# A change to a kernel

A Trainium2 kernel in Tile. Each change is traced through the code before it is run; then its result is given, and at the end why.

## The inputs

From the reference program:

~~~python
D_MODEL = 1024
BATCH = 1
SEQ = 128
DEPTH = 1
DEC_BATCH = 1
DEC_SEQ = 512
PAST_LEN = 128
GRID_W = 64
N_FOURIER_GROUPS = 4
FOURIER_GROUP_W = 128
D_FOURIER = N_FOURIER_GROUPS * FOURIER_GROUP_W
N_HEADS = 4
DK_HEAD = 128
DV_HEAD = 256
DK_TOT = N_HEADS * DK_HEAD
DV_TOT = N_HEADS * DV_HEAD
GATE_RANK = 16
GATE_TEMP = 16.0
CHUNK = 32
D_FF = 2816
N_MOD = 9
RMS_EPS = 1e-6
POS_BASE = 10000.0
IN_COLS = D_FOURIER + 2 * DK_TOT + 2 * DV_TOT + 2 * GATE_RANK + 2 * D_MODEL
kernel_name = "hybrid_fnet_gla_macaron_dit_step"
_drawn_inputs = setup_inputs
def setup_inputs(seed: int = 0) -> dict:
    key = jax.random.key(seed)
    ks = jax.random.split(key, 32)
    L, D = DEPTH, D_MODEL
    def nrm(k, shape, scale):
        return jax.random.normal(k, shape, jnp.float32) * scale
    def gain(k, shape):
        return 1.0 + 0.02 * jax.random.normal(k, shape, jnp.float32)
    st_shape = (DEC_BATCH, L, N_HEADS, DK_HEAD, DV_HEAD)
    return {
        "x_prompt": nrm(ks[0], (BATCH, SEQ, D), 1.0),
        "x_sample": nrm(ks[1], (DEC_BATCH, DEC_SEQ, D), 1.0),
        "state_gla_fwd": nrm(ks[2], st_shape, 1.0),
        "state_gla_bwd": nrm(ks[3], st_shape, 1.0),
        "c": nrm(ks[4], (DEC_BATCH, D), 1.0),
        "c_ctx": nrm(ks[5], (D,), 1.0),
        "w_ada": nrm(ks[6], (L, D, N_MOD * D), D ** -0.5),
        "b_ada": nrm(ks[7], (L, N_MOD * D), 0.02),
        "norm_ffn1": gain(ks[8], (L, D)),
        "w_ffn1_gate": nrm(ks[9], (L, D, D_FF), D ** -0.5),
        "w_ffn1_up": nrm(ks[10], (L, D, D_FF), D ** -0.5),
        "w_ffn1_down": nrm(ks[11], (L, D_FF, D), D_FF ** -0.5),
        "norm_mix": gain(ks[12], (L, D)),
        "w_in": nrm(ks[13], (L, D, IN_COLS), D ** -0.5),
        "w_alpha_fwd": nrm(ks[14], (L, GATE_RANK, DK_TOT), GATE_RANK ** -0.5),
        "b_alpha_fwd": nrm(ks[15], (L, DK_TOT), 0.1),
        "w_alpha_bwd": nrm(ks[16], (L, GATE_RANK, DK_TOT), GATE_RANK ** -0.5),
        "b_alpha_bwd": nrm(ks[17], (L, DK_TOT), 0.1),
        "gla_norm": gain(ks[18], (L, DV_TOT)),
        "w_proj_fourier": nrm(ks[19], (L, D_FOURIER, D), D_FOURIER ** -0.5),
        "w_proj_gla": nrm(ks[20], (L, DV_TOT, D), DV_TOT ** -0.5),
        "w_out": nrm(ks[21], (L, D, D), D ** -0.5),
        "norm_ffn2": gain(ks[22], (L, D)),
        "w_ffn2_gate": nrm(ks[23], (L, D, D_FF), D ** -0.5),
        "w_ffn2_up": nrm(ks[24], (L, D, D_FF), D ** -0.5),
        "w_ffn2_down": nrm(ks[25], (L, D_FF, D), D_FF ** -0.5),
        "final_norm": gain(ks[26], (D,)),
    }
def setup_inputs(seed=0):
    import zlib
    import numpy as np
    out = dict(_drawn_inputs(seed))
    spreads = {}
    factors = {'state_gla_fwd': 58.955,
     'state_gla_bwd': 49.054,
     'norm_ffn1': 6.811,
     'norm_mix': 3.625,
     'gla_norm': 34.552,
     'norm_ffn2': 20.63,
     'final_norm': 7.837,
     'b_alpha_bwd': 2.691}
    for name, (base, spread) in spreads.items():
        noise = np.random.default_rng([zlib.crc32(name.encode()), seed]).standard_normal(out[name].shape)
        drawn = base * np.exp(spread * noise) if base else spread * noise
        out[name] = __import__('jax').numpy.asarray(drawn.astype(out[name].dtype))
    for name, factor in factors.items():
        out[name] = (out[name] * factor).astype(out[name].dtype)
    return out
~~~

## The kernel

This version passes the check below.

~~~python
from contextlib import ExitStack
import concourse.bass as bass
import concourse.tile as tile
from concourse import mybir
from concourse._compat import with_exitstack
F32 = mybir.dt.float32
F32R = mybir.dt.float32r
U32 = mybir.dt.uint32
AF = mybir.ActivationFunctionType
ALU = mybir.AluOpType
P = 128
D = 1024
KD = 8
NL = 512
NC = 128
N = NL + NC
NH = N // 2
TT = N // P
DFF = 2816
H = 4
DV = 256
EPS = 1e-6
C_F, C_Q, C_K, C_V, C_R, C_A, C_G = 0, 512, 1024, 1536, 2560, 3584, 3616
NPAGES = 26
@with_exitstack
def trunk_kernel(ctx: ExitStack, tc: tile.TileContext, I, O):
    nc = tc.nc
    V, S, G, T, SP = nc.vector, nc.scalar, nc.gpsimd, nc.tensor, nc.sync
    const = ctx.enter_context(tc.tile_pool(name="const", bufs=1))
    pgs = ctx.enter_context(tc.tile_pool(name="pgs", bufs=NPAGES))
    wraw = ctx.enter_context(tc.tile_pool(name="wraw", bufs=2))
    wspl = ctx.enter_context(tc.tile_pool(name="wspl", bufs=4))
    small = ctx.enter_context(tc.tile_pool(name="small", bufs=2))
    psmm = ctx.enter_context(tc.tile_pool(name="psmm", bufs=2, space=bass.MemoryType.PSUM))
    pssc = ctx.enter_context(tc.tile_pool(name="pssc", bufs=1, space=bass.MemoryType.PSUM))
    pssm = ctx.enter_context(tc.tile_pool(name="pssm", bufs=2, space=bass.MemoryType.PSUM))
    dpool = ctx.enter_context(tc.tile_pool(name="dpool", bufs=1, space=bass.MemoryType.DRAM))
    uid = [0]
    def page(dt=F32):
        uid[0] += 1
        return pgs.tile([P, 2, N], dt, tag="pg", name=f"pg{uid[0]}")
    def mm_ps():
        uid[0] += 1
        return psmm.tile([P, 2, 512], F32, tag="mm", name=f"mm{uid[0]}")
    def sc_ps():
        uid[0] += 1
        return pssc.tile([P, 2, 512], F32, tag="sc", name=f"sc{uid[0]}")
    def sm_ps():
        uid[0] += 1
        return pssm.tile([P, 512], F32, tag="sm", name=f"sm{uid[0]}")
    def sm_tile(shape, tag, dt=F32):
        uid[0] += 1
        return small.tile(shape, dt, tag=tag, name=f"{tag}{uid[0]}")
    def load(w, r0, nk, c0, cols):
        uid[0] += 1
        raw = wraw.tile([P, 2048], F32, tag="wraw", name=f"wraw{uid[0]}")
        v = raw[:, 0:nk * cols].rearrange("p (k c) -> p k c", k=nk)
        SP.dma_start(out=v, in_=w[r0:r0 + nk * P, c0:c0 + cols].rearrange("(k p) c -> p k c", p=P))
        return v
    def split(hi, lo, src):
        S.activation(out=hi, in_=src, func=AF.Copy)
        V.tensor_tensor(out=lo, in0=src, in1=hi.bitcast(F32), op=ALU.subtract)
    def wsplit(src):
        nk, cols = src.shape[1], src.shape[2]
        uid[0] += 1
        t = wspl.tile([P, 2, 1152], F32R, tag="wspl", name=f"wspl{uid[0]}")
        hi = t[:, 0, 0:nk * cols].rearrange("p (k c) -> p k c", k=nk)
        lo = t[:, 1, 0:nk * cols].rearrange("p (k c) -> p k c", k=nk)
        split(hi, lo, src)
        return hi, lo
    def gemm_part(ps, w, acts, k, hf, nk):
        for ti, (a, b) in enumerate(((0, 0), (0, 1), (1, 0))):
            T.matmul(out=ps[:, hf, 0:NH], lhsT=w[a][:, k, :], rhs=acts[k][:, b, hf * NH:(hf + 1) * NH],
                     start=(k == 0 and ti == 0), stop=(k == nk - 1 and ti == 2))
    def gemm_w(ps, w, acts, hfs=(0, 1)):
        nk = len(acts)
        for k in range(nk):
            for ti, (a, b) in enumerate(((0, 0), (0, 1), (1, 0))):
                for hf in hfs:
                    T.matmul(out=ps[:, hf, 0:NH], lhsT=w[a][:, k, :], rhs=acts[k][:, b, hf * NH:(hf + 1) * NH],
                             start=(k == 0 and ti == 0), stop=(k == nk - 1 and ti == 2))
    def gemm_group(pss, ws, acts, by_half):
        nk = len(acts)
        for hf in range(2) if by_half else (None,):
            for k in range(nk):
                for ps, w in zip(pss, ws):
                    for h in (range(2) if hf is None else (hf,)):
                        gemm_part(ps, w, acts, k, h, nk)
    def ps_flat(ps):
        return ps[:, :, 0:NH]
    def halves(ap):
        return ap.rearrange("p (h n) -> p h n", h=2)
    SEGS = ((0, 0, 0, NH), (0, 1, NH, NL - NH), (1, 1, NL, NC))
    def ps_seg(ps, seg):
        _, hf, c0, n = seg
        o = c0 - hf * NH
        return ps[:, hf, o:o + n]
    def mm3(out, lhs, rhs, start=True, stop=True):
        T.matmul(out=out, lhsT=lhs[0], rhs=rhs[0], start=start, stop=False)
        T.matmul(out=out, lhsT=lhs[0], rhs=rhs[1], start=False, stop=False)
        T.matmul(out=out, lhsT=lhs[1], rhs=rhs[0], start=False, stop=stop)
    ident = const.tile([P, P + 1], F32, name="ident")
    SP.dma_start(out=ident, in_=I["k_id"])
    ones1 = ident[:, P:P + 1]
    ident = ident[:, 0:P]
    vec = page()
    rows = (("c", 8), ("c_ctx", 8), ("b_ada", 72), ("norm_ffn1", 8), ("norm_mix", 8), ("norm_ffn2", 8),
            ("b_alpha_fwd", 4), ("b_alpha_bwd", 4))
    vr = {}
    r = 0
    for name, n in rows:
        src = I[name]
        src = src.rearrange("a (r p) -> (a r) p", p=P) if len(src.shape) == 2 else src.rearrange("(r p) -> r p", p=P)
        SP.dma_start(out=vec[r:r + n, 0, 0:P], in_=src)
        vr[name] = r
        r += n
    ps = sm_ps()
    T.transpose(out=ps[:, 0:r], in_=vec[0:r, 0, 0:P], identity=ident[0:r, 0:r])
    vecT = const.tile([P, 128], F32, name="vecT")
    V.tensor_copy(vecT[:, 0:r], ps[:, 0:r])
    cs = const.tile([P, KD, 32], F32, name="cs")
    V.memset(cs, 0.0)
    S.activation(out=cs[:, :, 0:2].rearrange("p k r -> p r k"),
                 in_=vecT[:, 0:2 * KD].rearrange("p (r k) -> p r k", r=2), func=AF.Silu)
    negh = const.tile([P, 8], F32, name="negh")
    V.memset(negh, -0.5)
    mod = const.tile([P, 9, KD, 2], F32, name="mod")
    def ada(i, t0=0, nt=KD):
        cols = nt * P
        kp = D // cols
        ps = sm_ps()
        for k0 in range(0, KD, kp):
            raw = page().rearrange("p a n -> p (a n)")[:, 0:D].rearrange("p (k c) -> p k c", k=kp)
            SP.dma_start(out=raw, in_=I["w_ada"][k0 * P:(k0 + kp) * P, i * D + t0 * P:i * D + t0 * P + cols]
                         .rearrange("(k p) c -> p k c", p=P))
            for k in range(kp):
                wv = raw[:, k, :].rearrange("p (t j c) -> p j t c", j=4, c=32)
                for j in range(4):
                    T.matmul(out=ps[32 * j:32 * j + 32, 0:nt * 32].rearrange("p (t c) -> p t c", c=32),
                             lhsT=cs[:, k0 + k, :], rhs=wv[:, j],
                             start=(k0 + k == 0), stop=(k0 + k == KD - 1), tile_position=(0, 32 * j))
        tmp = sm_tile([P, KD * 32], "junk")
        V.transpose(out=tmp[:, 0:nt * 32], in_=ps[:, 0:nt * 32])
        c0 = vr["b_ada"] + i * KD + t0
        V.tensor_tensor(out=mod[:, i, t0:t0 + nt, :], in0=tmp[:, 0:nt * 32].rearrange("p (t c) -> p t c", c=32)[:, :, 0:2],
                        in1=vecT[:, c0:c0 + nt].unsqueeze(2).broadcast_to([P, nt, 2]), op=ALU.add)
    gsc = {}
    def make_gsc(stage, norm, t0=0, nt=KD):
        if stage not in gsc:
            gsc[stage] = const.tile([P, KD, 2], F32, name=f"gsc{stage}")
        c0 = vr[norm] + t0
        g = vecT[:, c0:c0 + nt].unsqueeze(2).broadcast_to([P, nt, 2])
        V.scalar_tensor_tensor(out=gsc[stage][:, t0:t0 + nt], in0=mod[:, 3 * stage + 1, t0:t0 + nt], scalar=1.0, in1=g,
                               op0=ALU.add, op1=ALU.mult)
    pos = page()
    posf = pos.rearrange("p a n -> p (a n)")
    SP.dma_start(out=posf[:, 0:4 * 72], in_=I["k_pos"])
    prow = posf[:, 0:32].rearrange("p (t r) -> p t r", t=4)
    pcol = posf[:, 32:32 + 256].rearrange("p (t c) -> p t c", t=4)
    xin = []
    for t in range(TT):
        pg = page()
        xt = pg.rearrange("p a n -> p (a n)")[:, 0:D]
        src = I["x_sample"][0, t * P:(t + 1) * P, :] if t < 4 else I["x_prompt"][0, :, :]
        SP.dma_start(out=xt, in_=src)
        xin.append(xt)
    xpg = [page() for _ in range(4)]
    X = [xpg[k // 2][:, k % 2, :] for k in range(KD)]
    for k in range(KD):
        ps = mm_ps()
        for t in range(TT):
            T.transpose(out=ps[:, t // 4, (t % 4) * P:(t % 4 + 1) * P], in_=xin[t][:, k * P:(k + 1) * P], identity=ident)
        lat = X[k][:, 0:NL].rearrange("p (r c) -> p r c", r=8)
        pe = (prow[:, k, :].unsqueeze(2).broadcast_to([P, 8, 64]) if k < 4
              else pcol[:, k - 4, :].unsqueeze(1).broadcast_to([P, 8, 64]))
        V.tensor_tensor(out=lat, in0=ps[:, 0, :].rearrange("p (r c) -> p r c", r=8), in1=pe, op=ALU.add)
        S.activation(out=X[k][:, NL:N], in_=ps[:, 1, 0:NC], func=AF.Copy)
    GB = 64
    NG = NH // GB
    HSEG = (((0, 0, NH),), ((0, NH, NL), (1, NL, N)))
    class Norm:
        def __init__(self, stage):
            self.stage = stage
            self.acc = page()
            self.hs = []
        def add(self, X, k, hf):
            a, b = hf * NH, (hf + 1) * NH
            if k == 0:
                S.activation(out=self.acc[:, 0, a:b], in_=X[k][:, a:b], func=AF.Square)
            else:
                sq = sm_tile([P, NH], "sqh")
                S.activation(out=sq, in_=X[k][:, a:b], func=AF.Square)
                V.tensor_tensor(out=self.acc[:, 0, a:b], in0=self.acc[:, 0, a:b], in1=sq, op=ALU.add)
        def stats(self, hf):
            a = hf * NH
            ps = sm_ps()
            for g in range(NG):
                T.matmul(out=ps[0:GB, g:g + 1], lhsT=self.acc[:, 0, a + g * GB:a + (g + 1) * GB], rhs=ones1,
                         start=True, stop=True)
            ms = sm_tile([P, 8], "ms")
            V.tensor_scalar(out=ms[0:GB, 0:NG], in0=ps[0:GB, 0:NG], scalar1=1.0 / D, scalar2=EPS,
                            op0=ALU.mult, op1=ALU.add)
            rs = sm_tile([P, 8], "rs")
            G.tensor_tensor(out=rs[0:GB, 0:NG], in0=ms[0:GB, 0:NG], in1=negh[0:GB, 0:NG], op=ALU.pow)
            rbp = page()
            rb = rbp.rearrange("p a n -> p (a n)")[0:GB, 0:NG * P].rearrange("p (g c) -> p g c", g=NG)
            V.tensor_copy(rb, rs[0:GB, 0:NG].unsqueeze(2).broadcast_to([GB, NG, P]))
            self.R = sm_ps()
            for g in range(NG):
                T.matmul(out=self.R[:, g * GB:(g + 1) * GB], lhsT=rb[:, g, :], rhs=ident[0:GB, 0:GB], start=True, stop=True)
        def apply(self, X, hf, ks=range(KD)):
            g, sh = gsc[self.stage], mod[:, 3 * self.stage]
            for k in ks:
                if len(self.hs) <= k:
                    self.hs.append(page(F32R))
                h = self.hs[k]
                t = sm_tile([P, NH], "hn")
                for r, a, b in HSEG[hf]:
                    o = a - hf * NH
                    V.scalar_tensor_tensor(out=t[:, o:o + b - a], in0=X[k][:, a:b], scalar=g[:, k, r:r + 1],
                                           in1=self.R[:, o:o + b - a], op0=ALU.mult, op1=ALU.mult)
                    S.activation(out=h[:, 0, a:b], in_=t[:, o:o + b - a], func=AF.Identity, bias=sh[:, k, r:r + 1])
                for r, a, b in HSEG[hf]:
                    o = a - hf * NH
                    V.scalar_tensor_tensor(out=h[:, 1, a:b], in0=t[:, o:o + b - a], scalar=sh[:, k, r:r + 1],
                                           in1=h[:, 0, a:b].bitcast(F32), op0=ALU.add, op1=ALU.subtract)
    def add_gated(ps, gate, X, k, hf):
        for r, a, b in HSEG[hf]:
            o = a - hf * NH
            V.scalar_tensor_tensor(out=X[k][:, a:b], in0=ps[:, hf, o:o + b - a], scalar=gate[:, k, r:r + 1],
                                   in1=X[k][:, a:b], op0=ALU.mult, op1=ALU.add)
    def halved(wd, r0, acts, gate, X, each, after):
        nk = len(acts)
        for hf in range(2):
            for mp in range(4):
                rd = load(wd, r0, nk, mp * 256, 256)
                for m in range(2):
                    k = 2 * mp + m
                    w = wsplit(rd[:, :, m * P:(m + 1) * P])
                    ps = mm_ps()
                    gemm_w(ps, w, acts, (hf,))
                    add_gated(ps, gate, X, k, hf)
                    each(k, hf)
            after(hf)
    def ffn(hs, wg, wu, wd, gate, X, by_half, each, after, fill=()):
        fill = list(fill)
        def finish(pg, pu, hid):
            g = sm_tile([P, N], "g")
            S.activation(out=halves(g), in_=ps_flat(pg), func=AF.Silu)
            t = sm_tile([P, N], "t")
            V.tensor_tensor(out=halves(t), in0=ps_flat(pu), in1=halves(g), op=ALU.mult)
            h = page(F32R)
            split(h[:, 0, :], h[:, 1, :], t)
            hid.append(h)
        for f0, nf in ((0, 8), (8, 8), (16, 6)):
            hid = []
            for fp in range(nf // 2):
                c0 = (f0 + 2 * fp) * P
                rg = load(wg, 0, KD, c0, 256)
                ru = load(wu, 0, KD, c0, 256)
                w = [wsplit(raw[:, :, f * P:(f + 1) * P]) for f in range(2) for raw in (rg, ru)]
                if f0 == 0 and fp == 0:
                    p = [mm_ps(), mm_ps(), sc_ps()]
                    gemm_group(p, w[0:3], hs, by_half)
                    finish(p[0], p[1], hid)
                    pu = mm_ps()
                    gemm_w(pu, w[3], hs)
                    finish(p[2], pu, hid)
                else:
                    for f in range(2):
                        pg = mm_ps()
                        gemm_w(pg, w[2 * f], hs)
                        pu = mm_ps()
                        gemm_w(pu, w[2 * f + 1], hs)
                        finish(pg, pu, hid)
                if fill:
                    fill.pop(0)()
            if f0 == 16:
                halved(wd, f0 * P, hid, gate, X, each, after)
                continue
            for mp in range(4):
                rd = load(wd, f0 * P, nf, mp * 256, 256)
                for m in range(2):
                    w = wsplit(rd[:, :, m * P:(m + 1) * P])
                    pd = mm_ps()
                    gemm_w(pd, w, hid)
                    for hf in range(2):
                        add_gated(pd, gate, X, 2 * mp + m, hf)
    def half_gate(i):
        t = const.tile([P, KD, 2], F32, name=f"hg{i}")
        V.tensor_scalar(out=t, in0=mod[:, i], scalar1=0.5, scalar2=None, op0=ALU.mult)
        return t
    nm = Norm(0)
    for hf in range(2):
        for k in range(KD):
            nm.add(X, k, hf)
    for q in range(2):
        ada(1, 4 * q, 4)
        ada(0, 4 * q, 4)
        make_gsc(0, "norm_ffn1", 4 * q, 4)
    nm.stats(0)
    nm1 = nm.R
    nm.stats(1)
    Rs = (nm1, nm.R)
    for k in range(KD):
        for hf in range(2):
            nm.R = Rs[hf]
            nm.apply(X, hf, (k,))
    hg = []
    def ada_fill(i):
        def f():
            ada(i)
            if i == 2:
                hg.append(half_gate(2))
            if i == 4:
                make_gsc(1, "norm_mix")
            if i == 7:
                make_gsc(2, "norm_ffn2")
            if i == 8:
                hg.append(half_gate(8))
        return f
    ada_fill(2)()
    nm2 = Norm(1)
    def after1(hf):
        nm2.stats(hf)
        nm2.apply(X, hf)
    ffn(nm.hs, I["w_ffn1_gate"], I["w_ffn1_up"], I["w_ffn1_down"], hg[0], X, False,
        lambda k, hf: nm2.add(X, k, hf), after1, [ada_fill(i) for i in (4, 3, 5, 7, 6, 8)])
    h2 = nm2.hs
    xd = dpool.tile([P, KD, N], F32, name="xd")
    for j in range(4):
        SP.dma_start(out=xd[:, 2 * j:2 * j + 2, :], in_=xpg[j])
    mk = const.tile([P, 8, P], F32, name="mk")
    SP.dma_start(out=mk, in_=I["k_msk"])
    eye = mk[:, 0, :]
    masks = mk
    w_in = I["w_in"]
    glp = page()
    glan = glp.rearrange("p a n -> p (a n)")[:, 0:D]
    SP.dma_start(out=glan, in_=I["gla_norm"][0, :].partition_broadcast(P))
    alp = page()
    alrT = alp[0:48, 0, :]
    wal = alp[0:48, 1, 0:512]
    SP.dma_start(out=wal[0:16, :], in_=I["w_alpha_fwd"])
    SP.dma_start(out=wal[32:48, :], in_=I["w_alpha_bwd"])
    def tok_weights(c0, n):
        out = []
        for k0 in (0, 4):
            hi, lo = wsplit(load(w_in, k0 * P, 4, c0, n))
            out += [(hi[:, i, :], lo[:, i, :]) for i in range(4)]
        return out
    def tok_gemm(ps_out, w, t):
        for k in range(KD):
            for ti, (a, b) in enumerate(((0, 0), (0, 1), (1, 0))):
                T.matmul(out=ps_out, lhsT=h2[k][:, a, t * P:(t + 1) * P], rhs=w[k][b],
                         start=(k == 0 and ti == 0), stop=(k == KD - 1 and ti == 2))
    def tok_page():
        return page().rearrange("p a n -> p (a n)").rearrange("p (t c) -> p t c", t=TT)
    def gate_r(dst, src, hd):
        S.activation(out=dst, in_=src, func=AF.Silu)
        V.tensor_tensor(out=dst, in0=dst, in1=glan[:, hd * DV:(hd + 1) * DV], op=ALU.mult)
    g_last = tok_page()
    alr = sm_tile([P, TT, 48], "sqh")
    V.memset(alr[:, :, 16:32], 0.0)
    w = tok_weights(C_R + (H - 1) * DV, DV + 32)
    for t in range(TT):
        ps = sm_ps()
        tok_gemm(ps[:, 0:DV + 32], w, t)
        V.tensor_copy(alr[:, t, 0:16], ps[:, DV:DV + 16])
        V.tensor_copy(alr[:, t, 32:48], ps[:, DV + 16:DV + 32])
        gate_r(g_last[:, t, :], ps[:, 0:DV], H - 1)
    ps = mm_ps()
    for t in range(TT):
        T.transpose(out=ps[0:48, t // 4, (t % 4) * P:(t % 4 + 1) * P], in_=alr[:, t, :], identity=ident)
    V.tensor_copy(alrT, ps.rearrange("p a n -> p (a n)")[0:48, 0:N])
    QS = 2.0 * float(P) ** -0.5
    oT = [page() for _ in range(4)]
    oTt = [oT[e // 2][:, e % 2, :] for e in range(8)]
    def head(hd):
        qk = page()
        for i, c0 in ((0, C_Q), (1, C_K)):
            raw = load(w_in, 0, KD, c0 + hd * P, P)
            w = wsplit(raw)
            ps = mm_ps()
            gemm_w(ps, w, h2)
            S.activation(out=halves(qk[:, i, :]), in_=ps_flat(ps), func=AF.Copy, scale=QS if i == 0 else 1.0)
        q2, kk = qk[:, 0, :], qk[:, 1, :]
        vt = tok_page()
        w = tok_weights(C_V + hd * DV, DV)
        for t in range(TT):
            ps = sm_ps()
            tok_gemm(ps[:, 0:DV], w, t)
            S.activation(out=vt[:, t, :], in_=ps[:, 0:DV], func=AF.Copy)
        gt = g_last
        if hd != H - 1:
            gt = tok_page()
            w = tok_weights(C_R + hd * DV, DV)
            for t in range(TT):
                ps = sm_ps()
                tok_gemm(ps[:, 0:DV], w, t)
                gate_r(gt[:, t, :], ps[:, 0:DV], hd)
        tot = page()
        t1 = page()
        t2 = page()
        for dr, bn in ((0, "b_alpha_fwd"), (1, "b_alpha_bwd")):
            ps = mm_ps()
            for hf in range(2):
                T.matmul(out=ps[:, hf, 0:NH], lhsT=wal[32 * dr:32 * dr + 16, hd * P:(hd + 1) * P],
                         rhs=alrT[32 * dr:32 * dr + 16, hf * NH:(hf + 1) * NH],
                         start=True, stop=True)
            bias = vecT[:, vr[bn] + hd:vr[bn] + hd + 1]
            V.tensor_scalar(out=halves(t1[:, dr, :]), in0=ps_flat(ps), scalar1=bias, scalar2=0.0, op0=ALU.add, op1=ALU.min)
            S.activation(out=halves(t2[:, dr, :]), in_=ps_flat(ps), func=AF.Abs, bias=bias)
        S.activation(out=t2, in_=t2, func=AF.Exp, scale=-1.0)
        S.activation(out=t2, in_=t2, func=AF.Ln, bias=1.0)
        V.tensor_tensor(out=t1, in0=t1, in1=t2, op=ALU.subtract)
        S.activation(out=tot, in_=t1, func=AF.Exp, scale=1.0 / 16.0)
        R = page()
        L = page()
        V.scalar_tensor_tensor(out=R[:, 0, :], in0=q2, scalar=0.5, in1=tot[:, 0, :], op0=ALU.mult, op1=ALU.mult)
        V.scalar_tensor_tensor(out=L[:, 1, :], in0=q2, scalar=0.5, in1=tot[:, 1, :], op0=ALU.mult, op1=ALU.mult)
        V.tensor_copy(R[:, 1, :], kk)
        V.tensor_copy(L[:, 0, :], kk)
        pt2 = page()
        PT = pt2[:, 0, :]
        PTc = PT.rearrange("p (c i) -> p c i", c=TT)
        sc = sc_ps()
        scf = sc.rearrange("p a n -> p (a n)")[:, 0:N]
        for c in range(TT):
            T.matmul(out=scf[:, c * P:(c + 1) * P], lhsT=kk[:, c * P:(c + 1) * P], rhs=q2[:, c * P:(c + 1) * P],
                     start=True, stop=True)
        V.tensor_tensor(out=PTc, in0=scf.rearrange("p (c i) -> p c i", c=TT),
                        in1=eye.unsqueeze(1).broadcast_to([P, TT, P]), op=ALU.mult)
        totf = [tot.rearrange("p a n -> p (a n)"), pt2[:, 1, :], t1.rearrange("p a n -> p (a n)")]
        Rf = R.rearrange("p a n -> p (a n)")
        Lf = L.rearrange("p a n -> p (a n)")
        cur = totf[0]
        comb = t2
        def side(ap, h, i):
            return ap.rearrange("p (b s i) -> p b s i", s=2, i=h)[:, :, i, :]
        for l in range(7):
            h = 1 << l
            sc = sc_ps()
            scf = sc.rearrange("p a n -> p (a n)")[:, 0:N]
            if l == 0:
                kc, qc = kk, comb[:, 1, :]
            else:
                kc, qc = comb[:, 0, :], comb[:, 1, :]
                S.activation(out=side(kc, h, 0), in_=side(L[:, 0, :], h, 0), func=AF.Copy)
                S.activation(out=side(kc, h, 1), in_=side(R[:, 1, :], h, 1), func=AF.Copy)
            S.activation(out=side(qc, h, 0), in_=side(L[:, 1, :], h, 0), func=AF.Copy)
            S.activation(out=side(qc, h, 1), in_=side(R[:, 0, :], h, 1), func=AF.Copy)
            for c in range(TT):
                T.matmul(out=scf[:, c * P:(c + 1) * P], lhsT=kc[:, c * P:(c + 1) * P], rhs=qc[:, c * P:(c + 1) * P],
                         start=True, stop=True)
            V.copy_predicated(PTc, masks[:, l + 1, :].bitcast(U32).unsqueeze(1).broadcast_to([P, TT, P]),
                              scf.rearrange("p (c i) -> p c i", c=TT))
            nb = 2 * N // (2 * h)
            rv = Rf.rearrange("p (b s i) -> p b s i", s=2, i=h)[:, :, 1, :]
            lv = Lf.rearrange("p (b s i) -> p b s i", s=2, i=h)[:, :, 0, :]
            tv = cur[:, 0:2 * nb].rearrange("p (b s) -> p b s", s=2)
            V.tensor_tensor(out=rv, in0=rv, in1=tv[:, :, 0:1].broadcast_to([P, nb, h]), op=ALU.mult)
            V.tensor_tensor(out=lv, in0=lv, in1=tv[:, :, 1:2].broadcast_to([P, nb, h]), op=ALU.mult)
            nxt = totf[1] if l % 2 == 0 else totf[2]
            V.tensor_tensor(out=nxt[:, 0:nb], in0=tv[:, :, 0], in1=tv[:, :, 1], op=ALU.mult)
            cur = nxt
        kt = page().rearrange("p a n -> p (a n)")[:, 0:8 * P].rearrange("p (s c) -> p s c", s=8)
        for dr, src, cs_ in ((0, L[:, 0, :], (0, 1, 2, 4)), (1, R[:, 1, :], (1, 2, 3, 4))):
            ps = sm_ps()
            for i, c in enumerate(cs_):
                T.transpose(out=ps[:, i * P:(i + 1) * P], in_=src[:, c * P:(c + 1) * P], identity=ident)
            S.activation(out=kt[:, dr * 4:dr * 4 + 4, :], in_=ps.rearrange("p (s c) -> p s c", s=4), func=AF.Copy)
        Sst = [None, None]
        for dr, name, order in ((0, "state_gla_fwd", (0, 1, 2)), (1, "state_gla_bwd", (3, 2, 1))):
            st = page().rearrange("p a n -> p (a n)").rearrange("p (c v) -> p c v", v=DV)
            Sst[dr] = st
            SP.dma_start(out=st[:, 0 if dr == 0 else 3, :], in_=I[name][0, 0, hd])
            for c in order:
                ps = sm_ps()
                slot = c if dr == 0 else 4 + c - 1
                T.matmul(out=ps[:, 0:DV], lhsT=kt[:, slot, :], rhs=vt[:, c, :], start=True, stop=True)
                cn = c + 1 if dr == 0 else c - 1
                V.scalar_tensor_tensor(out=st[:, cn, :], in0=st[:, c, :], scalar=cur[:, dr * TT + c:dr * TT + c + 1],
                                       in1=ps[:, 0:DV], op0=ALU.mult, op1=ALU.add)
            ps = sm_ps()
            T.matmul(out=ps[:, 0:DV], lhsT=kt[:, dr * 4 + 3, :], rhs=vt[:, 4, :], start=True, stop=True)
            S.activation(out=st[:, 4, :], in_=ps[:, 0:DV], func=AF.Copy)
            SP.dma_start(out=O[2 + dr][0, 0, hd], in_=st[:, 4, :])
        op = page().rearrange("p a n -> p (a n)").rearrange("p (t c) -> p t c", t=TT)
        ssq = sm_tile([P, 8], "ssq")
        for c in range(TT):
            ps = sm_ps()
            T.matmul(out=ps[:, 0:DV], lhsT=PTc[:, c, :], rhs=vt[:, c, :], start=True, stop=(c == 4))
            if c < 4:
                T.matmul(out=ps[:, 0:DV], lhsT=R[:, 0, c * P:(c + 1) * P], rhs=Sst[0][:, c, :], start=False, stop=False)
                T.matmul(out=ps[:, 0:DV], lhsT=L[:, 1, c * P:(c + 1) * P], rhs=Sst[1][:, c, :], start=False, stop=True)
            V.tensor_copy(op[:, c, :], ps[:, 0:DV])
            junk = sm_tile([P, DV], "junk")
            S.activation(out=junk, in_=op[:, c, :], func=AF.Square, accum_out=ssq[:, c:c + 1])
        ms = sm_tile([P, 8], "ms")
        V.tensor_scalar(out=ms[:, 0:TT], in0=ssq[:, 0:TT], scalar1=1.0 / DV, scalar2=EPS, op0=ALU.mult, op1=ALU.add)
        rs = sm_tile([P, 8], "rs")
        G.tensor_tensor(out=rs[:, 0:TT], in0=ms[:, 0:TT], in1=negh[:, 0:TT], op=ALU.pow)
        for c in range(TT):
            V.scalar_tensor_tensor(out=op[:, c, :], in0=op[:, c, :], scalar=rs[:, c:c + 1], in1=gt[:, c, :],
                                   op0=ALU.mult, op1=ALU.mult)
        for e in range(2):
            ps = sc_ps()
            psf = ps.rearrange("p a n -> p (a n)")[:, 0:N]
            for c in range(TT):
                T.transpose(out=psf[:, c * P:(c + 1) * P], in_=op[:, c, e * P:(e + 1) * P], identity=ident)
            S.activation(out=oTt[2 * hd + e], in_=psf, func=AF.Copy)
    for hd in (3, 0, 1, 2):
        head(hd)
    dft = []
    for j in range(4):
        raw = page()
        rawf = raw.rearrange("p a n -> p (a n)")[:, 0:512]
        SP.dma_start(out=rawf, in_=I["k_dft"][j * P:(j + 1) * P, :])
        t = page(F32R)
        split(t[:, 0, 0:512], t[:, 1, 0:512], rawf)
        dft.append((t[:, 0, 0:512], t[:, 1, 0:512]))
    raw = page()
    SP.dma_start(out=raw[:, 0, 0:256], in_=I["k_chn"])
    SP.dma_start(out=raw[:, 1, 0:256], in_=I["k_ctx"])
    chn = page(F32R)
    split(chn[:, 0, 0:512].rearrange("p (a n) -> p a n", a=2), chn[:, 1, 0:512].rearrange("p (a n) -> p a n", a=2),
          raw[:, :, 0:256])
    cc = [chn[:, i, 0:P] for i in range(2)]
    ss = [chn[:, i, P:2 * P] for i in range(2)]
    c1 = [chn[:, i, 2 * P:3 * P] for i in range(2)]
    s1 = [chn[:, i, 3 * P:4 * P] for i in range(2)]
    mT = []
    for g in range(4):
        raw = load(w_in, 0, KD, C_F + g * P, P)
        w = wsplit(raw)
        ps = mm_ps()
        gemm_w(ps, w, h2)
        fp = page()
        f = fp[:, 0, :]
        S.activation(out=halves(f), in_=ps_flat(ps), func=AF.Copy)
        eo = page()
        fe, fo, fn = eo[:, 0, 0:256], eo[:, 0, 256:512], eo[:, 1, 0:P]
        V.tensor_copy(fe[:, 0:1], f[:, 0:1])
        V.tensor_tensor(out=fe[:, 1:256], in0=f[:, 1:256], in1=f[:, 511:256:-1], op=ALU.add)
        V.memset(fo[:, 0:1], 0.0)
        V.tensor_tensor(out=fo[:, 1:256], in0=f[:, 1:256], in1=f[:, 511:256:-1], op=ALU.subtract)
        V.memset(fn, 0.0)
        V.tensor_copy(fn[:, 0:1], f[:, 256:257])
        V.tensor_copy(eo[:, 1, P:2 * P], f[:, NL:N])
        ehl = page(F32R)
        eol = page(F32R)
        split(ehl[:, 0, 0:512], ehl[:, 1, 0:512], eo[:, 0, 0:512])
        split(eol[:, 0, 0:256], eol[:, 1, 0:256], eo[:, 1, 0:256])
        u = sc_ps()
        uf = u.rearrange("p a n -> p (a n)")
        for j in range(2):
            mm3(uf[:, j * P:(j + 1) * P], [ehl[:, i, j * P:(j + 1) * P] for i in range(2)], cc)
            mm3(uf[:, (2 + j) * P:(3 + j) * P], [ehl[:, i, (2 + j) * P:(3 + j) * P] for i in range(2)], ss,
                stop=(j == 1))
            if j == 0:
                mm3(uf[:, 2 * P:3 * P], [eol[:, i, 0:P] for i in range(2)], cc, start=False)
        xc = [eol[:, i, P:2 * P] for i in range(2)]
        mm3(uf[:, 4 * P:5 * P], xc, cc)
        mm3(uf[:, 5 * P:6 * P], xc, ss)
        us = page(F32R)
        us2 = page(F32R)
        split(us[:, 0, 0:512], us[:, 1, 0:512], uf[:, 0:512])
        split(us2[:, 0, 0:256], us2[:, 1, 0:256], uf[:, 512:768])
        y = sc_ps()
        for j in range(4):
            mm3(y[:, 0, :], [us[:, i, j * P:(j + 1) * P] for i in range(2)], dft[j], start=(j == 0), stop=(j == 3))
        mm3(y[:, 1, 0:P], [us2[:, i, 0:P] for i in range(2)], c1, stop=False)
        mm3(y[:, 1, 0:P], [us2[:, i, P:2 * P] for i in range(2)], s1, start=False)
        m = page(F32R)
        yf = y.rearrange("p a n -> p (a n)")[:, 0:N]
        split(m[:, 0, :], m[:, 1, :], yf)
        mT.append(m)
    yap = [page() for _ in range(4)]
    ya = [yap[k // 2][:, k % 2, :] for k in range(KD)]
    for mp in range(4):
        rg = load(w_in, 0, KD, C_G + mp * 256, 256)
        rp = load(I["w_proj_fourier"], 0, 4, mp * 256, 256)
        for m in range(2):
            k = 2 * mp + m
            w = wsplit(rg[:, :, m * P:(m + 1) * P])
            ps = mm_ps()
            gemm_w(ps, w, h2)
            g = sm_tile([P, N], "g")
            S.activation(out=halves(g), in_=ps_flat(ps), func=AF.Sigmoid)
            w = wsplit(rp[:, :, m * P:(m + 1) * P])
            ps = mm_ps()
            gemm_w(ps, w, mT)
            V.tensor_tensor(out=halves(ya[k]), in0=ps_flat(ps), in1=halves(g), op=ALU.mult)
    gbp = [page() for _ in range(4)]
    gb = [gbp[k // 2][:, k % 2, :] for k in range(KD)]
    for mp in range(4):
        rg = load(w_in, 0, KD, C_G + D + mp * 256, 256)
        for m in range(2):
            w = wsplit(rg[:, :, m * P:(m + 1) * P])
            ps = mm_ps()
            gemm_w(ps, w, h2)
            S.activation(out=halves(gb[2 * mp + m]), in_=ps_flat(ps), func=AF.Sigmoid)
    ohl = []
    for e in range(8):
        t = page(F32R)
        split(t[:, 0, :], t[:, 1, :], oTt[e])
        ohl.append(t)
    yin = []
    for mp in range(4):
        rp = load(I["w_proj_gla"], 0, KD, mp * 256, 256)
        for m in range(2):
            k = 2 * mp + m
            w = wsplit(rp[:, :, m * P:(m + 1) * P])
            ps = mm_ps()
            gemm_w(ps, w, ohl)
            t = sm_tile([P, N], "t")
            V.tensor_tensor(out=halves(t), in0=ps_flat(ps), in1=halves(gb[k]), op=ALU.mult)
            V.tensor_tensor(out=t, in0=t, in1=ya[k], op=ALU.add)
            y = page(F32R)
            split(y[:, 0, :], y[:, 1, :], t)
            yin.append(y)
    xpg = [page() for _ in range(4)]
    X = [xpg[k // 2][:, k % 2, :] for k in range(KD)]
    for j in range(4):
        SP.dma_start(out=xpg[j], in_=xd[:, 2 * j:2 * j + 2, :])
    nm3 = Norm(2)
    def after2(hf):
        nm3.stats(hf)
        nm3.apply(X, hf)
    halved(I["w_out"], 0, yin, mod[:, 5], X, lambda k, hf: nm3.add(X, k, hf), after2)
    fng = page().rearrange("p a n -> p (a n)")[:, 0:D]
    SP.dma_start(out=fng, in_=I["final_norm"].partition_broadcast(P))
    groups = (((0, 128), (128, 256), (256, 320)), ((320, 384), (384, 512), (512, 640)))
    Y, fss = [], []
    for hf in range(2):
        Y.append([page().rearrange("p a n -> p (a n)")[:, 0:D] for _ in range(3)])
        fss.append(const.tile([P, 3, KD], F32, name=f"fss{hf}"))
        V.memset(fss[hf], 1.0)
    def each2(k, hf):
        ps = sm_ps()
        for i, (a, b) in enumerate(groups[hf]):
            T.transpose(out=ps[0:b - a, i * P:(i + 1) * P], in_=X[k][:, a:b], identity=ident)
        for i, (a, b) in enumerate(groups[hf]):
            n = b - a
            junk = sm_tile([P, KD * 32], "junk")
            S.activation(out=junk[0:n, 0:P], in_=ps[0:n, i * P:(i + 1) * P], func=AF.Square, accum_out=fss[hf][0:n, i, k:k + 1])
            V.tensor_tensor(out=Y[hf][i][0:n, k * P:(k + 1) * P], in0=ps[0:n, i * P:(i + 1) * P],
                            in1=fng[0:n, k * P:(k + 1) * P], op=ALU.mult)
    def after3(hf):
        ms = sm_tile([P, 8], "ms")
        V.tensor_reduce(out=ms[:, 0:3], in_=fss[hf], op=ALU.add, axis=mybir.AxisListType.X)
        V.tensor_scalar(out=ms[:, 0:3], in0=ms[:, 0:3], scalar1=1.0 / D, scalar2=EPS, op0=ALU.mult, op1=ALU.add)
        rs = sm_tile([P, 8], "rs")
        G.tensor_tensor(out=rs[:, 0:3], in0=ms[:, 0:3], in1=negh[:, 0:3], op=ALU.pow)
        for i, (a, b) in enumerate(groups[hf]):
            n = b - a
            y = Y[hf][i][0:n]
            for c0, c1, e in ((0, 640, V), (640, D, S)):
                if e is V:
                    V.tensor_scalar(out=y[:, c0:c1], in0=y[:, c0:c1], scalar1=rs[0:n, i:i + 1], scalar2=None, op0=ALU.mult)
                else:
                    S.activation(out=y[:, c0:c1], in_=y[:, c0:c1], func=AF.Copy, scale=rs[0:n, i:i + 1])
            dst = O[1][0, a:b, :] if a < NL else O[0][0, :, :]
            SP.dma_start(out=dst, in_=y)
    ffn(nm3.hs, I["w_ffn2_gate"], I["w_ffn2_up"], I["w_ffn2_down"], hg[1], X, True, each2, after3)
_INS = ["x_prompt", "x_sample", "state_gla_fwd", "state_gla_bwd", "c", "c_ctx", "w_ada", "b_ada", "norm_ffn1",
        "w_ffn1_gate", "w_ffn1_up", "w_ffn1_down", "norm_mix", "w_in", "w_alpha_fwd", "b_alpha_fwd", "w_alpha_bwd",
        "b_alpha_bwd", "gla_norm", "w_proj_fourier", "w_proj_gla", "w_out", "norm_ffn2", "w_ffn2_gate", "w_ffn2_up",
        "w_ffn2_down", "final_norm"]
_LAYERED = {"w_ada", "w_ffn1_gate", "w_ffn1_up", "w_ffn1_down", "w_in", "w_alpha_fwd", "w_alpha_bwd",
            "w_proj_fourier", "w_proj_gla", "w_out", "w_ffn2_gate", "w_ffn2_up", "w_ffn2_down"}
_OUTS = [((1, 128, 1024), "float32"), ((1, 512, 1024), "float32"),
         ((1, 1, 4, 128, 256), "float32"), ((1, 1, 4, 128, 256), "float32")]
def _shape_constants():
    import numpy as np
    j = np.arange(P)[:, None]
    i = np.arange(P)[None, :]
    kid = np.zeros((P, P + 1), np.float32)
    kid[:, 0:P] = np.eye(P)
    kid[:, P] = 1.0
    msk = np.zeros((P, 8, P), np.float32)
    msk[:, 0] = np.eye(P)
    for l in range(7):
        h = 1 << l
        msk[:, l + 1] = (i // (2 * h) == j // (2 * h)) & (i // h != j // h)
    nf = D // 4
    omega = (np.float32(10000.0) ** (-np.arange(nf, dtype=np.float32) / np.float32(nf))).astype(np.float32)
    ra = np.arange(8, dtype=np.float32)[None, :] * omega[:, None]
    ca = np.arange(64, dtype=np.float32)[None, :] * omega[:, None]
    prow = np.concatenate([np.sin(ra), np.cos(ra)], 0).astype(np.float32).reshape(4, P, 8).transpose(1, 0, 2)
    pcol = np.concatenate([np.sin(ca), np.cos(ca)], 0).astype(np.float32).reshape(4, P, 64).transpose(1, 0, 2)
    pos = np.concatenate([prow.reshape(P, -1), pcol.reshape(P, -1)], 1)
    t = np.arange(256)[:, None]
    u = np.arange(512)[None, :]
    ang = 2.0 * np.pi * ((t * u) % 512) / 512.0
    cos = np.cos(ang) / np.sqrt(512.0)
    sin = -np.sin(ang) / np.sqrt(512.0)
    sin[0] = (1.0 - 2.0 * (np.arange(512) % 2)) / np.sqrt(512.0)
    dft = np.concatenate([cos, sin], 0).astype(np.float32)
    a = 2.0 * np.pi * ((i * j) % P) / P
    chn = (np.concatenate([np.cos(a), np.sin(a)], 1) / np.sqrt(128.0)).astype(np.float32)
    cx = (np.concatenate([np.cos(a), -np.sin(a)], 1) / np.sqrt(128.0)).astype(np.float32)
    return {"k_id": kid, "k_msk": msk, "k_pos": np.ascontiguousarray(pos), "k_dft": dft, "k_chn": chn, "k_ctx": cx}
def kernel(**inputs):
    import numpy as _np
    import concourse.bacc as _bacc
    import concourse.tile as _tile
    from concourse import mybir as _mybir
    from concourse.bass_utils import run_bass_kernel_spmd as _run
    nc = _bacc.Bacc("TRN2", target_bir_lowering=False, num_devices=1)
    arrays, ins, outs = {}, {}, []
    host = {}
    for name in _INS:
        a = _np.asarray(inputs[name])
        host[name] = _np.ascontiguousarray(a[0] if name in _LAYERED else a)
    host.update(_shape_constants())
    for name, a in host.items():
        arrays[f"in_{name}_dram"] = a
        ins[name] = nc.dram_tensor(f"in_{name}_dram", a.shape, _mybir.dt.from_np(a.dtype), kind="ExternalInput").ap()
    for i, (shape, dtype) in enumerate(_OUTS):
        dt = _mybir.dt.from_np(_np.dtype(dtype))
        outs.append(nc.dram_tensor(f"out_{i}_dram", shape, dt, kind="ExternalOutput").ap())
    with _tile.TileContext(nc) as tc:
        trunk_kernel(tc, ins, outs)
    r = _run(nc, [arrays], core_ids=[0])
    return tuple(r.results[0][f"out_{i}_dram"] for i in range(len(_OUTS)))
~~~

## The check

Each version is built for the chip and then run in the instruction-level simulator with its race detector on. The run must end, and the outputs must be finite and agree with the reference within bounds. A version can fail by a data race, a semaphore race, a deadlock, NaN or inf, wrong values, a read of memory that it has not written, or a refusal by the build. The simulator fills memory that was never written with NaN and refuses most reads of bytes that still belong to an earlier tile. Tile gives a tile its slot at its first write; tiles of one tag take their slots in the order in which the code first writes them, while other ready work may be reordered; a deadlock over slots is found when the kernel is built. The race detector takes semaphore waits and drains, with what follows from them, as order. Queue order serves between TensorE's matmuls and transposes, except in the row-tile case below; on another engine it does not order a compute instruction's write after an earlier compute instruction's read, whatever the distance. It also counts as data races, when nothing orders them, two engines on one PSUM bank and 32-partition quadrant, reads included; two matmuls from different row tiles of one tiling mode into one bank and quadrant; and two Pool instructions in which different Q7 cores both read or both write the same 16 partitions, the cores being counted from each operand's start partition. A wait on an engine's compute instruction covers its earlier compute instructions. Most reads of SBUF or PSUM bytes last written under another tensor's name are refused, padding included.

## Change 1, to the kernel above

~~~diff
--- before.py
+++ after.py
@@ -359,46 +359,65 @@
     def gate_r(dst, src, hd):
         S.activation(out=dst, in_=src, func=AF.Silu)
         V.tensor_tensor(out=dst, in0=dst, in1=glan[:, hd * DV:(hd + 1) * DV], op=ALU.mult)
+    def proj_tok(w, n, each, ts):
+        for t0 in range(0, len(ts), 2):
+            ps = mm_ps()
+            for i, t in enumerate(ts[t0:t0 + 2]):
+                tok_gemm(ps[:, i, 0:n], w, t)
+                each(t, ps[:, i, 0:n])
+    def qk_weights(hd):
+        return [wsplit(load(w_in, 0, KD, c0 + hd * P, P)) for c0 in (C_Q, C_K)]
+    def qk_out(pss):
+        qk = page()
+        for i, ps in enumerate(pss):
+            S.activation(out=halves(qk[:, i, :]), in_=ps_flat(ps), func=AF.Copy, scale=QS if i == 0 else 1.0)
+        return qk
+    def proj_qk(hd):
+        pss = []
+        for w in qk_weights(hd):
+            pss.append(mm_ps())
+            gemm_w(pss[-1], w, h2)
+        return qk_out(pss)
+    def proj_v(hd):
+        vt = tok_page()
+        proj_tok(tok_weights(C_V + hd * DV, DV), DV,
+                 lambda t, ps: S.activation(out=vt[:, t, :], in_=ps, func=AF.Copy), range(TT))
+        return vt
+    def proj_r(hd):
+        gt = tok_page()
+        proj_tok(tok_weights(C_R + hd * DV, DV), DV, lambda t, ps: gate_r(gt[:, t, :], ps, hd), range(TT))
+        return gt
+    QS = 2.0 * float(P) ** -0.5
+    HL = H - 1
     g_last = tok_page()
     alr = sm_tile([P, TT, 48], "sqh")
     V.memset(alr[:, :, 16:32], 0.0)
-    w = tok_weights(C_R + (H - 1) * DV, DV + 32)
-    for t in range(TT):
-        ps = sm_ps()
-        tok_gemm(ps[:, 0:DV + 32], w, t)
+    def r_alr(t, ps):
         V.tensor_copy(alr[:, t, 0:16], ps[:, DV:DV + 16])
         V.tensor_copy(alr[:, t, 32:48], ps[:, DV + 16:DV + 32])
-        gate_r(g_last[:, t, :], ps[:, 0:DV], H - 1)
+        gate_r(g_last[:, t, :], ps[:, 0:DV], HL)
+    wqk = qk_weights(HL)
+    wr = tok_weights(C_R + HL * DV, DV + 32)
+    pss = [mm_ps(), mm_ps()]
+    for k in range(KD):
+        for ps, w in zip(pss, wqk):
+            gemm_part(ps, w, h2, k, 0, KD)
+    for t in range(2):
+        ps = sm_ps()
+        tok_gemm(ps[:, 0:DV + 32], wr, t)
+        r_alr(t, ps[:, 0:DV + 32])
+    for k in range(KD):
+        for ps, w in zip(pss, wqk):
+            gemm_part(ps, w, h2, k, 1, KD)
+    qk_first = qk_out(pss)
+    proj_tok(wr, DV + 32, r_alr, (2, 3, 4))
     ps = mm_ps()
     for t in range(TT):
         T.transpose(out=ps[0:48, t // 4, (t % 4) * P:(t % 4 + 1) * P], in_=alr[:, t, :], identity=ident)
     V.tensor_copy(alrT, ps.rearrange("p a n -> p (a n)")[0:48, 0:N])
-    QS = 2.0 * float(P) ** -0.5
-    oT = [page() for _ in range(4)]
-    oTt = [oT[e // 2][:, e % 2, :] for e in range(8)]
-    def head(hd):
-        qk = page()
-        for i, c0 in ((0, C_Q), (1, C_K)):
-            raw = load(w_in, 0, KD, c0 + hd * P, P)
-            w = wsplit(raw)
-            ps = mm_ps()
-            gemm_w(ps, w, h2)
-            S.activation(out=halves(qk[:, i, :]), in_=ps_flat(ps), func=AF.Copy, scale=QS if i == 0 else 1.0)
+    oTt = [None] * 8
+    def head(hd, qk):
         q2, kk = qk[:, 0, :], qk[:, 1, :]
-        vt = tok_page()
-        w = tok_weights(C_V + hd * DV, DV)
-        for t in range(TT):
-            ps = sm_ps()
-            tok_gemm(ps[:, 0:DV], w, t)
-            S.activation(out=vt[:, t, :], in_=ps[:, 0:DV], func=AF.Copy)
-        gt = g_last
-        if hd != H - 1:
-            gt = tok_page()
-            w = tok_weights(C_R + hd * DV, DV)
-            for t in range(TT):
-                ps = sm_ps()
-                tok_gemm(ps[:, 0:DV], w, t)
-                gate_r(gt[:, t, :], ps[:, 0:DV], hd)
         tot = page()
         t1 = page()
         t2 = page()
@@ -464,6 +483,8 @@
             nxt = totf[1] if l % 2 == 0 else totf[2]
             V.tensor_tensor(out=nxt[:, 0:nb], in0=tv[:, :, 0], in1=tv[:, :, 1], op=ALU.mult)
             cur = nxt
+        vt = proj_v(hd)
+        gt = g_last if hd == HL else proj_r(hd)
         kt = page().rearrange("p a n -> p (a n)")[:, 0:8 * P].rearrange("p (s c) -> p s c", s=8)
         for dr, src, cs_ in ((0, L[:, 0, :], (0, 1, 2, 4)), (1, R[:, 1, :], (1, 2, 3, 4))):
             ps = sm_ps()
@@ -504,14 +525,28 @@
         for c in range(TT):
             V.scalar_tensor_tensor(out=op[:, c, :], in0=op[:, c, :], scalar=rs[:, c:c + 1], in1=gt[:, c, :],
                                    op0=ALU.mult, op1=ALU.mult)
+        op2 = page()
+        oTt[2 * hd], oTt[2 * hd + 1] = op2[:, 0, :], op2[:, 1, :]
         for e in range(2):
             ps = sc_ps()
             psf = ps.rearrange("p a n -> p (a n)")[:, 0:N]
             for c in range(TT):
                 T.transpose(out=psf[:, c * P:(c + 1) * P], in_=op[:, c, e * P:(e + 1) * P], identity=ident)
             S.activation(out=oTt[2 * hd + e], in_=psf, func=AF.Copy)
-    for hd in (3, 0, 1, 2):
-        head(hd)
+    qk = qk_first
+    for hd in (HL, 0, 1, 2):
+        head(hd, qk)
+        if hd != 2:
+            qk = proj_qk((hd + 1) % H)
+    gbp = [page() for _ in range(4)]
+    gb = [gbp[k // 2][:, k % 2, :] for k in range(KD)]
+    for mp in range(4):
+        rg = load(w_in, 0, KD, C_G + D + mp * 256, 256)
+        for m in range(2):
+            w = wsplit(rg[:, :, m * P:(m + 1) * P])
+            ps = mm_ps()
+            gemm_w(ps, w, h2)
+            S.activation(out=halves(gb[2 * mp + m]), in_=ps_flat(ps), func=AF.Sigmoid)
     dft = []
     for j in range(4):
         raw = page()
@@ -592,15 +627,6 @@
             ps = mm_ps()
             gemm_w(ps, w, mT)
             V.tensor_tensor(out=halves(ya[k]), in0=ps_flat(ps), in1=halves(g), op=ALU.mult)
-    gbp = [page() for _ in range(4)]
-    gb = [gbp[k // 2][:, k % 2, :] for k in range(KD)]
-    for mp in range(4):
-        rg = load(w_in, 0, KD, C_G + D + mp * 256, 256)
-        for m in range(2):
-            w = wsplit(rg[:, :, m * P:(m + 1) * P])
-            ps = mm_ps()
-            gemm_w(ps, w, h2)
-            S.activation(out=halves(gb[2 * mp + m]), in_=ps_flat(ps), func=AF.Sigmoid)
     ohl = []
     for e in range(8):
         t = page(F32R)
~~~

### Trace

1. The hunks in diff order.
 - First hunk: adds `proj_tok` (tag "mm", two token tiles per PSUM tile, one bank each), `qk_weights`, `qk_out`, `proj_qk`, `proj_v` and `proj_r`. It reworks the `alr`/`g_last` preamble, holding four "wspl" tiles and two "mm" tiles, and makes `oTt` a list filled later. `head` takes `qk` as an argument.
 - Second hunk: `vt` and `gt` are produced after the seven levels.
 - Third hunk: a page `op2` per head replaces the `oT` pages, `proj_qk` runs between heads, and the `gbp` block (4 pages, tag "pg") now sits before `dft`.
 - Fourth hunk: removes that `gbp` block from after the `ya` loop.

2. Preamble, "wspl" (bufs=4). `wqk` takes 2 tiles, each 8*128 = 1024 of 1152 columns. `wr` takes 2, each 4*288 = 1152 columns. Is a fifth wanted while all four are live? The next one belongs to `proj_v(3)`, after the last use of `wr` in `proj_tok(wr, DV + 32, r_alr, (2, 3, 4))`. Four slots suffice. "wraw" tiles are read only by their own split, so two rotate.

3. Preamble, PSUM. `pss = [mm_ps(), mm_ps()]` takes both "mm" slots. Half 0 writes bank 0 of each and half 1 writes bank 1, and `gemm_part` starts each bank at k=0, ti=0. The token tiles t=0,1 use "sm" meanwhile, and those cover tokens 0..255, inside half 0 (320). `qk_out` reads both tiles before `proj_tok` asks for a third "mm" tile. Then t=2,3 go to banks 0 and 1 of one tile and t=4 to bank 0 of the next. Each output is 288 fp32, below 512. Each bank holds one accumulation group, so no start clears another's bits.

4. `alr` is written at t=0,1 through "sm" and at t=2,3,4 through "mm", with columns 16:32 zeroed by the memset, so all 48 columns of five tiles are there before the transposes. It sits in tag "sqh", whose next user is `nm3.add`, far later.

5. Operands. `qk_out` hands `head` the page with scale QS on i=0, as the removed lines did. `(hd + 1) % H` after hd=3 gives 0, then 1, then 2, matching the loop order. `oTt[2*hd]` and `oTt[2*hd+1]` are set for all four heads, so no None remains. `QS` is defined before its first use.

6. Pages in the heads, 26 slots. In the last head, during the levels: h2 8, glp 1, earlier op2 3, qk 1, tot/t1/t2 3, R/L/pt2 3, which makes 19. After the levels `cur` is `totf[1]` (l=6 is even), which is inside pt2. So tot, t1, t2 and qk are done: 8+1+3+3 = 15, then vt, gt, kt, two st, op and op2 give 22. That fits.

7. Pages after the heads. glp and alp have finished. Live across the Fourier section:
 - h2: 8, because the `ya` loop still runs `gemm_w(ps, w, h2)` for `rg`.
 - op2: 4, read only by `split(t[:, 0, :], t[:, 1, :], oTt[e])` later.
 - gbp: 4, now written before `dft` and read by `in1=halves(gb[k])` in the `yin` loop.
 - dft `t`: 4, needed for each group's `y`.
 - chn: 1.
 The sum is 21. The `raw` pages are transient, and 21 plus one raw is 22.

8. The g loop, by hand. Per group: fp, then eo; fp ends with `V.tensor_copy(eo[:, 1, P:2 * P], f[:, NL:N])`. Then ehl is filled from eo[:, 0], and eol from eo[:, 1]. Hence eo, ehl and eol are live together.
 - g=0: 21+3 = 24.
 - g=1: one m held, 22+3 = 25.
 - g=2: two held, 23+3 = 26, exactly full.
 - g=3: three held, base 24. fp 25, eo 26, fp ends, ehl 26, and eol would be the 27th.
 Before the move the base at g=3 was 20 and the peak 23.

9. Can any of the 26 be released before eol's first write at g=3?
 - eo: its bytes 0:256 of row 1 are the source of `split(eol[:, 0, 0:256], eol[:, 1, 0:256], eo[:, 1, 0:256])`, so it waits for eol.
 - mT 0..2: read in the `ya` loop, whose `gemm_w(ps, w, mT)` needs all four groups.
 - h2: the gate GEMMs of the `ya` loop could be hoisted in principle. Yet each `g` tile is in tag "g" with bufs 2 and is freed only through `ya`, which needs mT[3]. So all eight gates cannot finish and h2 stays.
 - op2: its readers write ohl pages, whose first writes come after eol's in the same tag.
 - gb: read after a GEMM over ohl.
 - dft and chn: read by this same group's later matmuls.

10. That leaves ehl. Its j=0 products precede the eol one, but j=1 reads `ehl[:, i, P:2P]` and `ehl[:, i, 3P:4P]` after `mm3(uf[:, 2 * P:3 * P], [eol...], cc, start=False)`. Could the j=1 products be issued early, freeing ehl? All of these write bank 0 of `u` (columns 0..511). If bank order is kept, j=1 waits for the eol product, which waits for the slot: a cycle. If it were not kept, the start of j=1 would clear the bank's bits, and the eol product with start=False would overwrite its partial sum. The Trainium skill's PSUM page says exactly that of a second first matmul in one bank and quadrant. So on a chip such a hoisting would give wrong numbers.

11. Remaining place: the later sections. `ya`: h2 8 + op2 4 + gb 4 + mT 4 + ya 4 = 24. `ohl`: op2 4 + gb 4 + ya 4 + ohl 8 = 20. These fit, so the only overflow is at g=3.

12. Weighing: the preamble and head changes close. The gbp move holds four pages through the Fourier loop, and at g=3 the 27th page is wanted while no holder can end without it. The forecast is a deadlock over the "pg" slots, found when the kernel is built. Wrong values come a distant second, by the hoisting in step 10.

Verdict before the run: it deadlocks (chance of passing: 4 in 100).

### Result

The version deadlocked.

~~~text
DeadlockException: Deadlock detected!
Tile pg826_8272 (needed by I-8275, InstActivation from kernel.py::61) is waiting for a slot of tag 'pg' of pool 'pgs' (bufs=26); all of that tag's slots are held by pg413_4525, pg415_4530, pg417_4535, pg419_4540, pg421_4545, pg423_4550, pg425_4555, pg427_4560, pg540_5501, pg609_6124, pg678_6747, pg747_7370, pg750_7385, pg751_7386, pg752_7387, pg753_7388, pg775_7823, pg777_7828, pg779_7833, pg781_7838, pg783_7844, pg795_7964, pg807_8084, pg819_8204, pg824_8263, pg825_8271.
Tile wraw860_8671 (needed by I-8672, InstDMACopy from kernel.py::58) is waiting for a slot of tag 'wraw' of pool 'wraw' (bufs=2); all of that tag's slots are held by wraw848_8501, wraw849_8503.
Tile wspl855_8588 (needed by I-8589, InstActivation from kernel.py::61) is waiting for a slot of tag 'wspl' of pool 'wspl' (bufs=4); all of that tag's slots are held by wspl841_8389, wspl846_8472, wspl850_8505, wspl853_8559.
Tile mm851_8508 (needed by I-8509, InstMatmult from kernel.py::80) is waiting for a slot of tag 'mm' of pool 'psmm' (bufs=2); all of that tag's slots are held by mm842_8392, mm847_8475.
If the tiles on a line above must be live at the same time, raise bufs= for their tag or give some of them another tag.
  line 750, in kernel: with _tile.TileContext(nc) as tc:
~~~

## Trying a fix

Steps 8 to 10 found this fault: `pg826_8272` is the g=3 `eol`, the 27th page of tag "pg"; `pg824_8263` and `pg825_8271` are `eo` and `ehl`. The early `gbp` block set it off. Moving the compact `eol` to another tag supplies one page.

~~~diff
--- before.py
+++ after.py
@@ -585,5 +585,5 @@
         V.tensor_copy(eo[:, 1, P:2 * P], f[:, NL:N])
         ehl = page(F32R)
-        eol = page(F32R)
+        eol = sm_tile([P, 2, 256], "t", F32R)
         split(ehl[:, 0, 0:512], ehl[:, 1, 0:512], eo[:, 0, 0:512])
         split(eol[:, 0, 0:256], eol[:, 1, 0:256], eo[:, 1, 0:256])
~~~

At g=3 the 24 held pages plus `eo` and `ehl` make 26; later `us` and `us2` follow the release of those two and again make 26. `eol` uses 512 words per partition, inside tag "t"'s 640, so no space is added. Its two slots rotate after each group's `u` products, and every byte read is written. Exact fullness of "pg" remains the main risk, with a hidden later cycle less likely. Chance of passing: 91 in 100.

The patched version passed the check.

The run confirms that moving one page's worth of data is enough at g=3; it tested neither a chip nor other placements. The patch cures the fault for the check and keeps the early gate block and every product. `eol` gives up its place among 26 pages for two rotating slots shared with the later `t` tiles of `yin`, so a third waits for the first. Tag "g", equally wide, is another candidate, which was not run.

## Why change 1 failed

The check states that tiles of a tag get slots at their first write, in code order; a slot comes back only after its holder's last use. In the first kernel these lines were protected because the gate block followed the `ya` loop: the base at g=3 was 20 pages and the peak 23, three below the limit.

On a chip. The build stops while the instructions are being ordered, so no program exists and nothing reaches a chip.

The trace in hindsight. Step 8 decided it with the count 24 + 3, and steps 9 and 10 held in showing that neither `eo` nor `ehl` could end before `eol`. Step 9's "bytes 0:256" is a slip, since these are 256 fp32 columns; it changes nothing.

Step 9's doubt about gates running ahead is settled too. Besides tag "g", the message shows "mm" full (mm842 and mm847, the projection products for k=0 and 1) and mm851 waiting, so `h2` could not be released.

The wrong values named second in step 12 needed a hoisting of the j=1 products that did not occur, and the patched version keeps that order of code. Step 11's totals were not reached in the failing version; the patched version holds the same pages there and passed.

To carry over. When a block that fills pool pages is moved ahead of a loop that allocates from the same tag, add the pages that stay live to the count at the loop's fullest point, which is the last trip where results accumulate. If the count passes the pool's slots, check that some holder can end before the next first write.
